# A change to a kernel

A Trainium2 kernel in Tile. Each change is traced through the code before it is run; then its result is given, and at the end why.

## The inputs

From the reference program:

~~~python
D_MODEL = 2048
BATCH = 1
SEQ = 256
DEPTH = 2
GRID_W = 64
HEAD_DIM = 128
N_HEADS = 16
N_KV = 4
GROUP = N_HEADS // N_KV
Q_WIDTH = N_HEADS * HEAD_DIM
KV_WIDTH = N_KV * HEAD_DIM
AXIS_DIM = HEAD_DIM // 2
ROPE_THETA = 10000.0
Q_BLOCK = 128
N_FOURIER_GROUPS = 4
FOURIER_GROUP_DIM = 256
F_WIDTH = N_FOURIER_GROUPS * FOURIER_GROUP_DIM
IN_WIDTH = Q_WIDTH + 2 * KV_WIDTH + F_WIDTH
N_BRANCHES = 2
MEM_TOKENS = 256
X_HEADS = 4
X_HEAD_DIM = 128
X_WIDTH = X_HEADS * X_HEAD_DIM
D_FF = 5632
CONV_WIDTH = 3
EPS = 1e-6
kernel_name = "hybrid_gqa_fourier_memxattn_convffn_encoder"
_drawn_inputs = setup_inputs
def setup_inputs(seed: int = 0) -> dict:
    key = jax.random.key(seed)
    ks = jax.random.split(key, 24)
    L = DEPTH
    def dense(k, shape, fan_in):
        return jax.random.normal(k, shape, jnp.float32) * (fan_in ** -0.5)
    def gain(k, shape):
        return 1.0 + 0.02 * jax.random.normal(k, shape, jnp.float32)
    return {
        'x': jax.random.normal(ks[0], (BATCH, SEQ, D_MODEL), jnp.float32),
        'mem': jax.random.normal(ks[1], (BATCH, MEM_TOKENS, D_MODEL), jnp.float32),
        'mix_pre_g': gain(ks[2], (L, D_MODEL)),
        'w_in': dense(ks[3], (L, D_MODEL, IN_WIDTH), D_MODEL),
        'q_norm_g': gain(ks[4], (L, HEAD_DIM)),
        'k_norm_g': gain(ks[5], (L, HEAD_DIM)),
        'w_attn_o': dense(ks[6], (L, Q_WIDTH, D_MODEL), Q_WIDTH),
        'w_four_o': dense(ks[7], (L, F_WIDTH, D_MODEL), F_WIDTH),
        'w_gate': dense(ks[8], (L, D_MODEL, N_BRANCHES * D_MODEL), D_MODEL),
        'b_gate': 0.01 * jax.random.normal(ks[9], (L, N_BRANCHES * D_MODEL), jnp.float32),
        'w_mix_o': dense(ks[10], (L, D_MODEL, D_MODEL), D_MODEL),
        'mix_post_g': gain(ks[11], (L, D_MODEL)),
        'xa_pre_g': gain(ks[12], (L, D_MODEL)),
        'mem_norm_g': gain(ks[13], (L, D_MODEL)),
        'w_xq': dense(ks[14], (L, D_MODEL, X_WIDTH), D_MODEL),
        'w_xkv': dense(ks[15], (L, D_MODEL, 2 * X_WIDTH), D_MODEL),
        'w_xo': dense(ks[16], (L, X_WIDTH, D_MODEL), X_WIDTH),
        'xa_post_g': gain(ks[17], (L, D_MODEL)),
        'ffn_pre_g': gain(ks[18], (L, D_MODEL)),
        'w_up': dense(ks[19], (L, D_MODEL, 2 * D_FF), D_MODEL),
        'conv_w': dense(ks[20], (L, CONV_WIDTH, 2 * D_FF), CONV_WIDTH),
        'conv_b': 0.01 * jax.random.normal(ks[21], (L, 2 * D_FF), jnp.float32),
        'w_down': dense(ks[22], (L, D_FF, D_MODEL), D_FF),
        'ffn_post_g': gain(ks[23], (L, D_MODEL)),
    }
def setup_inputs(seed=0):
    import zlib
    import numpy as np
    out = dict(_drawn_inputs(seed))
    spreads = {}
    factors = {'q_norm_g': 8.0,
     'k_norm_g': 8.0,
     'b_gate': 8.0,
     'mix_post_g': 2.939,
     'xa_pre_g': 3.614,
     'xa_post_g': 3.38,
     'ffn_pre_g': 2.933,
     'conv_b': 6.088,
     'ffn_post_g': 4.243}
    for name, (base, spread) in spreads.items():
        noise = np.random.default_rng([zlib.crc32(name.encode()), seed]).standard_normal(out[name].shape)
        drawn = base * np.exp(spread * noise) if base else spread * noise
        out[name] = __import__('jax').numpy.asarray(drawn.astype(out[name].dtype))
    for name, factor in factors.items():
        out[name] = (out[name] * factor).astype(out[name].dtype)
    return out
~~~

## The kernel

This version passes the check below.

~~~python
from contextlib import ExitStack
import numpy as np
import concourse.bass as bass
import concourse.tile as tile
from concourse import mybir
from concourse._compat import with_exitstack
F32 = mybir.dt.float32
F32R = mybir.dt.float32r
AF = mybir.ActivationFunctionType
ALU = mybir.AluOpType
AX = mybir.AxisListType
PSUM = bass.MemoryType.PSUM
P = 128
D = 2048
T = 256
L = 2
KT = D // P
NH = 16
NKV = 4
GRP = NH // NKV
DFF = 5632
NQ = 4
QK = DFF // P // NQ
EPS = 1e-6
UW = 2048
HW = 1024
O_MIXPRE, O_MIXPOST, O_XAPRE, O_MEMG, O_XAPOST, O_FFNPRE, O_FFNPOST = range(0, 112, 16)
O_BG, O_CW0, O_CW1, O_CW2, O_CB, O_QG, O_KG, NPAR = 112, 144, 232, 320, 408, 496, 497, 498
C_ID, C_COS, C_SIN, NCON = 0, 128, 384, 640
C_T1, C_CC, C_SC, NDFT = 0, 512, 1024, 1536
@with_exitstack
def encoder(ctx: ExitStack, tc: tile.TileContext, t, out):
    nc = tc.nc
    def pool(name, bufs=1, **kw):
        return ctx.enter_context(tc.tile_pool(name=name, bufs=bufs, **kw))
    cp = pool("const")
    big = pool("big")
    wp = pool("weights", 2)
    t1 = pool("tmp1", 5)
    t2 = pool("tmp2", 5)
    sm = pool("small", 4)
    ps_mm = pool("ps_mm", 4, space=PSUM)
    ps_sc = pool("ps_sc", 2, space=PSUM)
    ps_pt = pool("ps_pt", 1, space=PSUM)
    ps_pv = pool("ps_pv", 1, space=PSUM)
    ones = cp.tile([P, P], F32, tag="ones", name="ones")
    nc.vector.memset(ones, 1.0)
    eps_t = cp.tile([P, 1], F32, tag="eps", name="eps_t")
    nc.vector.memset(eps_t, EPS)
    zero_t = cp.tile([P, 2], F32, tag="zero", name="zero_t")
    nc.vector.memset(zero_t, 0.0)
    con = cp.tile([P, NCON], F32, tag="con", name="con")
    ident = con[:, C_ID : C_ID + P]
    cos_t = con[:, C_COS : C_COS + T]
    sin_t = con[:, C_SIN : C_SIN + T]
    pars = [cp.tile([P, NPAR], F32, tag=f"par{l}", name=f"par{l}") for l in range(L)]
    X = big.tile([P, KT, T], F32, tag="X", name="X")
    def load_x(k, n):
        nc.sync.dma_start(X[:, k : k + n], t["x"][:, k * T : (k + n) * T].rearrange("p (k n) -> p k n", k=n))
    def tmp1(name, dt=F32):
        return t1.tile([P, T], dt, tag="t1", name=name)
    def tmp2(name, dt=F32):
        return t2.tile([P, 2, T], dt, tag="t2", name=name)
    def psum(name):
        return ps_mm.tile([P, 512], F32, tag="mm", name=name)
    def psum_pv(name):
        return ps_pv.tile([P, 512], F32, tag="pv", name=name)
    def psum_pt(name):
        return ps_pt.tile([P, 512], F32, tag="pt", name=name)
    def load(src, n=UW, loads=1):
        w = wp.tile([P, UW], F32, tag="w32", name="w32")
        m = n // loads
        for c in range(0, n, m):
            nc.sync.dma_start(w[:, c : c + m], src[:, c : c + m])
        return w
    class Unit:
        def __init__(self, src, n=UW, w=None):
            self.n = n
            self.w = load(src, n) if w is None else w
            self.parts = []
        def split(self, pieces=None):
            for c in range(HW * len(self.parts), self.n, HW):
                if pieces == 0:
                    break
                pieces = pieces and pieces - 1
                m = min(HW, self.n - c)
                hi = wp.tile([P, HW], F32R, tag="whi", name="whi", bufs=4)
                nc.scalar.copy(hi[:, :m], self.w[:, c : c + m])
                lo = wp.tile([P, HW], F32R, tag="wlo", name="wlo", bufs=4)
                nc.vector.tensor_sub(lo[:, :m], self.w[:, c : c + m], hi[:, :m].bitcast(F32))
                self.parts.append((hi, lo))
        def __call__(self, col, width=P):
            hi, lo = self.parts[col // HW]
            c = col % HW
            return hi[:, c : c + width], lo[:, c : c + width]
    def unit(src, n=UW):
        w = Unit(src, n)
        w.split()
        return w
    def block(ps, w, col, a, first, last):
        hi, lo = w(col)
        nc.tensor.matmul(ps, hi, a, start=first, stop=False, skip_group_check=True)
        nc.tensor.matmul(ps[:, :T], lo, a[:, 0:T], start=False, stop=last, skip_group_check=True)
    def block_merged(ps, w, col, a, first, last):
        hi, lo = w(col)
        for i, (x, y) in enumerate(((hi, a[:, :T]), (hi, a[:, T:]), (lo, a[:, :T]))):
            nc.tensor.matmul(ps[:, :T], x, y, start=first and i == 0, stop=last and i == 2)
    def flat(a, kt):
        return a[:, kt].rearrange("p s n -> p (s n)")
    def ws_chunk(src, A, nkt, name="ws", blk=block, between=None):
        w = unit(src, nkt * P)
        ps = psum(name)
        for k in range(nkt):
            blk(ps, w, k * P, flat(A, k), k == 0, k == nkt - 1)
            if k == 8 and between is not None:
                between()
        return ps
    def ko_ws(src, A, dst):
        w = Unit(src[0])
        w.split(1)
        yield
        w.split()
        yield
        pss = [psum(f"ko{j}") for j in range(4)]
        for g in range(4):
            ahead = unit(src[g + 1]) if g < 3 else None
            yield
            for k in range(4):
                kt = 4 * g + k
                for j in range(4):
                    block_merged(pss[j], w, k * 512 + j * P, flat(A, kt), kt == 0, kt == KT - 1)
            w = ahead
            if g == 3:
                for j in range(4):
                    nc.scalar.copy(dst[j], pss[j][:, :T])
            yield
    def ko_as(src, A, pss, w0=None):
        w = Unit(src[0], w=w0)
        w.split(1)
        yield
        w.split()
        yield
        pss += [psum(f"as{j}") for j in range(2)]
        for g in range(4):
            ahead = unit(src[g + 1]) if g < 3 else None
            yield
            for k in range(4):
                kt = 4 * g + k
                hi, lo = w(k * 512, 512)
                for j in range(2):
                    ah = A[:, kt, 0, j * P : (j + 1) * P]
                    al = A[:, kt, 1, j * P : (j + 1) * P]
                    nc.tensor.matmul(pss[j], ah, hi, start=kt == 0, stop=False)
                    nc.tensor.matmul(pss[j], ah, lo, start=False, stop=False)
                    nc.tensor.matmul(pss[j], al, hi, start=False, stop=kt == KT - 1)
            w = ahead
            yield
    def run(gen):
        for _ in gen:
            pass
    def merge(ps, dst):
        b = tmp1("half")
        nc.scalar.copy(b, ps[:, T : 2 * T])
        nc.vector.tensor_add(dst, ps[:, :T], b)
    def split(src, dst):
        nc.scalar.copy(dst[:, 0], src)
        nc.vector.tensor_sub(dst[:, 1], src, dst[:, 0].bitcast(F32))
    def scaled_split(src, gain, dst):
        nc.scalar.activation(dst[:, 0], src, AF.Copy, scale=gain)
        return nc.vector.scalar_tensor_tensor(
            out=dst[:, 1], in0=src, scalar=gain, in1=dst[:, 0].bitcast(F32), op0=ALU.mult, op1=ALU.subtract
        )
    class Sums:
        def __init__(self, name, ps, ahead):
            self.acc = sm.tile([P, 2, T], F32, tag="acc", name=name, bufs=2)
            self.ps = ps
            self.ahead = ahead
            self.n = self.seen = 0
            self.waiting = []
        def add(self, src):
            pair = len(src.shape) == 3
            if self.n < 2 and not (self.n and pair):
                sq = self.acc if pair else self.acc[:, self.n]
            else:
                sq = tmp2("sq") if pair else tmp1("sq1")
            nc.scalar.activation(sq, src, AF.Square)
            if 1 < self.n < self.ahead:
                acc = self.acc if pair else self.acc[:, self.n % 2]
                nc.gpsimd.tensor_add(acc, acc, sq)
            self.n += 2 if pair else 1
            if self.n == self.ahead:
                nc.gpsimd.tensor_add(self.acc[:, 0], self.acc[:, 0], self.acc[:, 1])
                self.waiting.append((self.acc[:, 0], self.n))
            elif self.n > self.ahead:
                self.waiting += [(sq[:, 0], 1), (sq[:, 1], 1)] if pair else [(sq, 1)]
        def flush(self):
            if self.seen == 0 and self.waiting:
                nc.tensor.matmul(self.ps[:, 0:2], ones, zero_t, start=True, stop=False, skip_group_check=True)
            for a, n in self.waiting:
                self.seen += n
                for j in range(2):
                    nc.tensor.matmul(
                        self.ps[:, j : j + 1],
                        a[:, j * P : (j + 1) * P],
                        ones[:, 0:1],
                        start=False,
                        stop=self.seen == KT,
                        skip_group_check=True,
                    )
            self.waiting = []
    def rstd(ps):
        s = sm.tile([P, 2], F32, tag="std_t", name="std_t")
        root = nc.scalar.activation(s, ps[:, 0:2], AF.Sqrt, scale=1.0 / D, bias=eps_t)
        r = sm.tile([P, 2], F32, tag="rstd_t", name="rstd_t")
        nc.vector.reciprocal(r, s)
        return r, root
    def spread(r, ps):
        n = r.shape[1]
        for j in range(n):
            dg = sm.tile([P, P], F32, tag="dg", name="dg", bufs=2)
            i = nc.vector.tensor_scalar_mul(dg, ident, r[:, j : j + 1])
            nc.tensor.matmul(ps[:, j * P : (j + 1) * P], ones, dg, start=True, stop=True, skip_group_check=True)
        return i
    def rsqrt(v, name):
        shape = list(v.shape)
        r = sm.tile(shape, F32, tag=f"{name}_r", name="r", bufs=1)
        nc.scalar.activation(r, v, AF.Sqrt)
        nc.vector.reciprocal(r, r)
        a = sm.tile(shape, F32, tag=f"{name}_a", name="a", bufs=1)
        nc.vector.scalar_tensor_tensor(out=a, in0=v, scalar=-0.5, in1=r, op0=ALU.mult, op1=ALU.mult)
        nc.vector.tensor_mul(a, a, r)
        nc.vector.scalar_tensor_tensor(out=r, in0=a, scalar=1.5, in1=r, op0=ALU.add, op1=ALU.mult)
        return r
    def sqrt_ahead(src):
        j = sm.tile([P, 1], F32, tag="junk", name="junk")
        nc.scalar.activation(j, src, AF.Sqrt)
    class Pre:
        def __init__(self, sums):
            self.sums = sums
        def tokens(self, eps=False):
            self.sums.flush()
            self.t, _ = rstd(self.sums.ps)
            if eps:
                self.et = sm.tile([P, 2], F32, tag="et", name="et", bufs=2)
                nc.vector.tensor_scalar(
                    self.et, self.sums.ps[:, 0:2], EPS / D, EPS * EPS, op0=ALU.mult, op1=ALU.add
                )
        def everywhere(self):
            ps = self.sums.ps
            spread(self.t, ps[:, T:])
            self.b = sm.tile([P, T], F32, tag="rb", name="rb", bufs=1)
            nc.scalar.copy(self.b, ps[:, T:])
    def post_pre(y, ysum, gains, A, feed, fill=None):
        if fill is not None:
            next(fill)
        if feed is not None:
            next(feed)
        ysum.flush()
        ps = ysum.ps
        rt, root = rstd(ps)
        diag = spread(rt, ps[:, T:])
        if fill is not None:
            next(fill)
        if A is not None:
            sums = Sums("acc_pre", psum_pt("ps_pre"), KT)
        R = ps[:, T:]
        for k in range(0, KT, 2):
            for i in range(2 if k == 0 and A is not None else 1):
                kk = slice(i, i + 1) if k == 0 and A is not None else slice(k, k + 2)
                m = kk.stop - kk.start
                d = tmp2("dx")
                nc.vector.tensor_mul(d[:, :m], y[:, kk], R[:, None, :].to_broadcast([P, m, T]))
                on_pool = k > 0 if A is not None else k % 8 != 2 and k != 14
                (nc.gpsimd if on_pool else nc.vector).tensor_add(X[:, kk], X[:, kk], d[:, :m])
                if k == 0 and i == 0:
                    R = tmp1("rb_post")
                    nc.scalar.copy(R, ps[:, T:])
                if A is not None:
                    for c in range(kk.start, kk.stop):
                        lo = scaled_split(X[:, c], gains[c], A[:, c])
                        if c == 0 or c % 4 == 1 or c % 4 == 3:
                            with tc.issue_after(lo.ins):
                                next(feed)
            if A is not None:
                if k >= 4:
                    sums.add(X[:, k - 4 : k - 2])
                if k == 6 and fill is not None:
                    run(fill)
            else:
                nc.sync.dma_start(out[:, k * T : (k + 2) * T].rearrange("p (k n) -> p k n", k=2), X[:, k : k + 2])
        if A is not None:
            for k in (KT - 4, KT - 2):
                sums.add(X[:, k : k + 2])
        return None if A is None else Pre(sums)
    def att_scores(q, k, qs):
        sc = ps_sc.tile([P, 2, T], F32, tag="sc", name="sc")
        for j in range(2):
            nc.tensor.matmul(sc[:, j], q[:, j * P : (j + 1) * P], k, start=True, stop=True)
        mx = sm.tile([P, 2], F32, tag="mx", name="mx")
        nc.vector.tensor_reduce(mx, sc, axis=AX.X, op=ALU.max)
        nb = sm.tile([P, 2], F32, tag="nb", name="nb")
        nc.vector.scalar_tensor_tensor(out=nb, in0=mx, scalar=-1.0, in1=qs, op0=ALU.mult, op1=ALU.mult)
        e = tmp2("e")
        su = sm.tile([P, 2], F32, tag="su", name="su")
        for j in range(2):
            nc.scalar.activation(
                e[:, j], sc[:, j], AF.Exp, scale=qs[:, j : j + 1], bias=nb[:, j : j + 1], accum_out=su[:, j : j + 1]
            )
        ri = sm.tile([P, 2], F32, tag="ri", name="ri")
        nc.vector.reciprocal(ri, su)
        for j in range(2):
            nc.vector.tensor_scalar_mul(e[:, j], e[:, j], ri[:, j : j + 1])
        return e
    def att_out(h, e, v, o):
        pt = psum_pt("pt").rearrange("p (k n) -> p k n", k=2)
        for kt in range(2):
            for j in range(2):
                nc.tensor.transpose(pt[:, kt, j * P : (j + 1) * P], e[:, j, kt * P : (kt + 1) * P], ident)
        et = tmp2("et")
        nc.scalar.copy(et, pt)
        pv = psum_pv("pv")
        for kt in range(2):
            nc.tensor.matmul(pv[:, :T], v(kt), et[:, kt], start=kt == 0, stop=kt == 1)
        nc.scalar.copy(o[:, h, 0], pv[:, :T])
        nc.vector.tensor_sub(o[:, h, 1], pv[:, :T], o[:, h, 0].bitcast(F32))
    def gains_of(p_, g0):
        return [p_[:, g0 + k : g0 + k + 1] for k in range(KT)]
    def operand(name):
        return big.tile([P, KT, 2, T], F32R, tag="A", name=name)
    sqrt_ahead(eps_t)
    par = pars[0]
    nc.sync.dma_start(par[:, :O_MIXPOST], t["par"][0][:, :O_MIXPOST])
    load_x(0, 2)
    w0 = load(t["w_vu"][0, 0, 0], loads=2)
    load_x(2, 2)
    nc.sync.dma_start(par[:, O_MIXPOST:], t["par"][0][:, O_MIXPOST:])
    A = operand("A_mix")
    pss_v = []
    feed = ko_as(t["w_vu"][0, 0], A, pss_v, w0)
    gains = gains_of(par, O_MIXPRE)
    sums = Sums("acc_x", psum_pt("ps_pre"), KT)
    for k in range(KT):
        if k % 4 == 0 and k < 12:
            load_x(k + 4, 4)
        scaled_split(X[:, k], gains[k], A[:, k])
        if k == 1:
            next(feed)
            next(feed)
        if k % 2:
            sums.add(X[:, k - 1 : k + 1])
            next(feed)
    nc.sync.dma_start(con, t["con"])
    pre = Pre(sums)
    for l in range(1, L):
        nc.sync.dma_start(pars[l], t["par"][l])
    rm_b = rm_t = None
    for l in range(L):
        qkvu = big.tile([P, 32, T], F32, tag="C", name="qkvu")
        q_r, k_r = qkvu[:, 0:16], qkvu[:, 16:20]
        v_s = qkvu[:, 20:24].rearrange("p (k a) n -> p k (a n)", k=2)
        u_s = qkvu[:, 24:32].rearrange("p (k a) n -> p k (a n)", k=2)
        hb = sm.tile([P, 2 * KT], F32, tag="hb", name="hb", bufs=1)
        nc.vector.tensor_scalar_mul(hb, par[:, O_BG : O_BG + 2 * KT], 0.5)
        def token_major(pss, dst):
            for j in range(2):
                nc.scalar.activation(dst(j), pss[j], AF.Copy, scale=pre.t[:, j : j + 1])
        pss = []
        feed = ko_as(t["w_vu"][l, 1], A, pss)
        for _ in range(4):
            next(feed)
        pre.tokens(True)
        token_major(pss_v, lambda j: v_s[:, j])
        run(feed)
        token_major(pss, lambda j: u_s[:, j, 0:512])
        pss = []
        run(ko_as(t["w_vu"][l, 2], A, pss))
        pre.everywhere()
        token_major(pss, lambda j: u_s[:, j, 512:1024])
        def rope(raw, g, dst):
            x2 = tmp2("x2")
            for a, b in ((0, 32), (32, 0), (64, 96), (96, 64)):
                nc.scalar.activation(x2[a : a + 32], raw[b : b + 32], AF.Copy, scale=par[b : b + 32, g : g + 1])
            nc.vector.scalar_tensor_tensor(
                out=dst, in0=raw, scalar=par[:, g : g + 1], in1=cos_t[:, None, :].to_broadcast([P, 2, T]),
                op0=ALU.mult, op1=ALU.mult,
            )
            nc.vector.tensor_mul(x2, x2, sin_t[:, None, :].to_broadcast([P, 2, T]))
            nc.vector.tensor_add(dst, dst, x2)
        def heads(w, i, n, g, dst):
            raw = tmp2("raw")
            for j in range(2):
                merge(ws_chunk(w[j], A, KT, name="qk"), raw[:, j])
                if j == 0:
                    yield
            sq = tmp2("hsq")
            nc.scalar.activation(sq, raw, AF.Square)
            rope(raw, g, dst)
            yield
            ps = psum_pv("ps_h")
            for a in range(2):
                for j in range(2):
                    nc.tensor.matmul(
                        ps[:, 2 * a + j : 2 * a + j + 1],
                        sq[:, a, j * P : (j + 1) * P],
                        ones[:, 0:1],
                        start=True,
                        stop=True,
                    )
            nc.vector.scalar_tensor_tensor(
                out=n[:, i : i + 2],
                in0=ps[:, 0:4].rearrange("p (a j) -> p a j", a=2),
                scalar=1.0 / P,
                in1=pre.et[:, None, :].to_broadcast([P, 2, 2]),
                op0=ALU.mult,
                op1=ALU.add,
            )
        kn = sm.tile([P, NKV, 2], F32, tag="kn", name="kn", bufs=1)
        qs = sm.tile([P, NH, 2], F32, tag="qs", name="qs", bufs=1)
        pairs = [(j, kn, O_KG, k_r, 0) for j in range(0, NKV, 2)] + [(j, qs, O_QG, q_r, NKV) for j in range(0, NH, 2)]
        before = None
        for j, n, g, dst, w0 in pairs:
            this = heads([t["w_qk"][l, w0 + j + i] for i in range(2)], j, n, g, dst[:, j : j + 2])
            next(this)
            if before is not None:
                run(before)
            next(this)
            before = this
            if n is qs and j == 0:
                kn = rsqrt(kn, "kn")
            if n is qs and j in (2, 4):
                i = j - 2
                ps = psum_pt("ps_kn")
                spread(kn[:, i : i + 2].rearrange("p a j -> p (a j)"), ps)
                kk = k_r[:, i : i + 2]
                nc.vector.tensor_mul(kk, kk, ps.rearrange("p (a n) -> p a n", a=2))
        dft = wp.tile([P, UW], F32, tag="w32", name="dft")
        nc.sync.dma_start(dft[:, :NDFT], t["dft"])
        dft_s = dft[:, C_T1 : C_T1 + 2 * T].rearrange("p (k n) -> p k n", k=2)
        dft_c = dft[:, C_CC : C_CC + 2 * T].rearrange("p (k n) -> p k n", k=2)
        dft_n = dft[:, C_SC : C_SC + 2 * T].rearrange("p (k n) -> p k n", k=2)
        F = big.tile([P, 8, 2, T], F32R, tag="F", name="F")
        def tokens(g):
            ab = tmp2("ab")
            ps = psum("dft1")
            for c in range(2):
                for k in range(2):
                    nc.tensor.matmul(
                        ps[:, c * T : (c + 1) * T],
                        u_s[:, k, (2 * g + c) * P : (2 * g + c + 1) * P],
                        dft_s[:, k],
                        start=k == 0,
                        stop=k == 1,
                    )
            nc.scalar.copy(ab.rearrange("p a n -> p (a n)"), ps)
            return ab
        def channels(g, ab):
            for m in range(2):
                ps = psum("dft2")
                for lo, hi, tab2 in ((0, 129, dft_c), (129, 256, dft_n)):
                    for k in range(2):
                        nc.tensor.matmul(
                            ps[:, lo:hi],
                            tab2[:, k, m * P : (m + 1) * P],
                            ab[:, k, lo:hi],
                            start=k == 0,
                            stop=k == 1,
                        )
                even = tmp1("even")
                nc.scalar.copy(even[:, :129], ps[:, :129])
                f = tmp1("f")
                nc.vector.tensor_sub(f[:, 1:128], even[:, 1:128], ps[:, 129:256])
                nc.vector.tensor_add(f[:, 255:128:-1], even[:, 1:128], ps[:, 129:256])
                nc.vector.tensor_copy(f[:, 0:129:128], even[:, 0:129:128])
                split(f, F[:, 2 * g + m])
        ab = [tokens(0)]
        run(before)
        for g in range(1, 4):
            ab.append(tokens(g))
            channels(g - 1, ab[g - 1])
        qs = rsqrt(qs, "qs")
        nc.vector.tensor_scalar_mul(qs, qs, float(P) ** -0.5)
        channels(3, ab[3])
        O = big.tile([P, NH, 2, T], F32R, tag="B", name="O")
        e = [None] * (NH + 1)
        for h in range(NH + 1):
            if h < NH:
                e[h] = att_scores(q_r[:, h], k_r[:, h // GRP], qs[:, h])
            if h:
                j = (h - 1) // GRP
                att_out(h - 1, e[h - 1], lambda kt, j=j: v_s[:, kt, j * P : (j + 1) * P], O)
        M = big.tile([P, KT, 2, T], F32R, tag="C", name="M")
        fw = None
        for c in range(KT):
            gate = []
            for b in range(2):
                g = tmp1("gate")
                merge(ws_chunk(t["w_g"][l, 2 * c + b], A, KT, name="g"), g)
                nc.vector.tensor_mul(g, g, pre.b)
                gate.append(g)
                nc.scalar.activation(g, g, AF.Tanh, scale=0.5, bias=hb[:, b * KT + c : b * KT + c + 1])
            if c % 2 == 0:
                fw = unit(t["w_fo"][l, c // 2])
            ps = psum("f")
            for k in range(8):
                block(ps, fw, (c % 2) * 1024 + k * P, flat(F, k), k == 0, k == 7)
            f = tmp1("fo")
            merge(ps, f)
            nc.vector.scalar_tensor_tensor(out=gate[1], in0=gate[1], scalar=1.0, in1=f, op0=ALU.add, op1=ALU.mult)
            a = tmp1("ao")
            merge(ws_chunk(t["w_ao"][l, c], O, KT, name="a"), a)
            nc.vector.scalar_tensor_tensor(out=gate[0], in0=gate[0], scalar=1.0, in1=a, op0=ALU.add, op1=ALU.mult)
            nc.vector.tensor_add(gate[0], gate[0], gate[1])
            scaled_split(gate[0], 0.5, M[:, c])
        def projected(src, A_in, nkt, per, g_post, between=None):
            y = big.tile([P, KT, T], F32, tag="F", name="y")
            ysum = Sums("acc_y", psum_pv("ps_post"), KT - 4 if per > 1 else KT - 2)
            gains = gains_of(par, g_post)
            raw = None
            for c0 in range(0, KT, per):
                w = unit(src[c0 // per], per * nkt * P)
                for i in range(per):
                    c = c0 + i
                    ps = psum("y")
                    whole = per > 1 or c == KT - 1
                    for k in range(nkt):
                        (block_merged if whole else block)(
                            ps, w, (i * nkt + k) * P, flat(A_in, k), k == 0, k == nkt - 1
                        )
                        if c == KT - 1 and k == 8:
                            ysum.flush()
                    if whole:
                        ysum.add(ps[:, :T])
                        nc.vector.tensor_scalar_mul(y[:, c], ps[:, :T], gains[c])
                    else:
                        if raw is None:
                            raw = tmp2("yraw")
                        r = raw[:, c % 2]
                        merge(ps, r)
                        nc.scalar.activation(y[:, c], r, AF.Copy, scale=gains[c])
                        if c == KT - 2:
                            ysum.add(r)
                        elif c % 2:
                            ysum.add(raw)
                            raw = None
                    if c == 1:
                        sqrt_ahead(ysum.acc[:, 0, 0:1])
                    if between is not None:
                        between(c)
            return y, ysum
        MA = big.tile([P, KT, 2, T], F32R, tag="B", name="MA")
        msum = Sums("acc_m", psum_pt("ps_m"), KT) if l == 0 else None
        held = []
        def memory(c, MA, p_, msum=None):
            if c % 2 == 0:
                m = tmp2("m")
                nc.sync.dma_start(m, t["mem"][:, c * T : (c + 2) * T].rearrange("p (k n) -> p k n", k=2))
                held[:] = [m]
                if msum is not None:
                    msum.add(m)
            scaled_split(held[0][:, c % 2], p_[:, O_MEMG + c : O_MEMG + c + 1], MA[:, c])
        y, ysum = projected(t["w_mo"][l], M, KT, 1, O_MIXPOST, lambda c: memory(c, MA, par, msum))
        if l == 0:
            ps = msum.ps
            msum.flush()
            r, _ = rstd(ps)
            rm_t = cp.tile([P, 2], F32, tag="rm_t", name="rm_t")
            nc.vector.tensor_copy(rm_t, r)
            spread(rm_t, ps[:, T:])
            rm_b = cp.tile([P, T], F32, tag="rm_b", name="rm_b")
            nc.scalar.copy(rm_b, ps[:, T:])
        xb = big.tile([P, 16, T], F32, tag="C", name="xb")
        qx, kx = xb[:, 0:4], xb[:, 4:8]
        vx = xb[:, 8:12].rearrange("p (k a) n -> p k (a n)", k=2)
        def memory_key(src, MA, dst):
            w = unit(src)
            yield
            ps = psum_pt("kx")
            for k in range(KT):
                block(ps, w, k * P, flat(MA, k), k == 0, k == KT - 1)
            yield
            merge(ps, dst)
            nc.vector.tensor_mul(dst, dst, rm_b)
        A = operand("A_xa")
        feed = ko_ws(t["w_xq"][l], A, [qx[:, j] for j in range(4)])
        pre = post_pre(y, ysum, gains_of(par, O_XAPRE), A, feed, memory_key(t["w_xk"][l, 1 if l else 0], MA, kx[:, 1 if l else 0]))
        for j in range(2 if l else 1, 4):
            run(memory_key(t["w_xk"][l, j], MA, kx[:, j]))
        if l:
            nc.scalar.copy(kx[:, 0], kx_next)
        pre.tokens()
        qsx = sm.tile([P, 2], F32, tag="qsx", name="qsx")
        nc.vector.tensor_scalar_mul(qsx, pre.t, float(P) ** -0.5)
        ex = [att_scores(qx[:, h], kx[:, h], qsx) for h in range(4)]
        pss = []
        run(ko_as(t["w_xv"][l], MA, pss))
        for j in range(2):
            nc.scalar.activation(vx[:, j], pss[j], AF.Copy, scale=rm_t[:, j : j + 1])
        OX = big.tile([P, 4, 2, T], F32R, tag="A", name="OX")
        for h in range(4):
            att_out(h, ex[h], lambda kt, h=h: vx[:, kt, h * P : (h + 1) * P], OX)
        y, ysum = projected(t["w_xo"][l], OX, 4, 4, O_XAPOST)
        A = operand("A_ff")
        first = [tmp2("up0"), tmp2("up1")]
        first = [first[j // 2][:, j % 2] for j in range(4)]
        feed = ko_ws(t["w_up_ko"][l], A, first)
        pre = post_pre(y, ysum, gains_of(par, O_FFNPRE), A, feed)
        def conv(u, c, name):
            nc.vector.tensor_mul(u, u, pre.b)
            r = tmp1(name)
            nc.scalar.activation(
                r, u, AF.Identity, scale=par[:, O_CW1 + c : O_CW1 + c + 1], bias=par[:, O_CB + c : O_CB + c + 1]
            )
            nc.vector.scalar_tensor_tensor(
                out=r[:, 1:T], in0=u[:, 0 : T - 1], scalar=par[:, O_CW0 + c : O_CW0 + c + 1], in1=r[:, 1:T],
                op0=ALU.mult, op1=ALU.add,
            )
            nc.vector.scalar_tensor_tensor(
                out=r[:, 0 : T - 1], in0=u[:, 1:T], scalar=par[:, O_CW2 + c : O_CW2 + c + 1], in1=r[:, 0 : T - 1],
                op0=ALU.mult, op1=ALU.add,
            )
            return r
        NC = DFF // P
        G = [None] * NQ
        def up(c):
            qt, i = divmod(c, QK)
            if i == 0:
                G[qt] = big.tile([P, QK, 2, T], F32R, tag="C" if qt % 2 == 0 else "B", name="G")
            r = []
            for b in range(2):
                if c < 2:
                    u = first[2 * c + b]
                else:
                    u = tmp1("u")
                    ps = third[b] if c == 2 else ws_chunk(t["w_up"][l, 2 * (c - 2) + b], A, KT, name="up")
                    merge(ps, u)
                r.append(conv(u, b * NC + c, "cv"))
            nc.scalar.activation(r[0], r[0], AF.Gelu_apprx_tanh)
            nc.vector.tensor_mul(r[0], r[0], r[1])
            split(r[0], G[qt][:, i])
        third = [ws_chunk(t["w_up"][l, 0], A, KT, name="up")]
        pre.tokens()
        third.append(ws_chunk(t["w_up"][l, 1], A, KT, name="up"))
        pre.everywhere()
        MA_next = None
        AHEAD = 1
        done = 0
        y = None
        for qt in range(NQ):
            until = min(NC, (qt + 1) * QK + (AHEAD if qt + 1 < NQ else 0))
            for c in range(done, until):
                up(c)
            done = until
            if qt == 0:
                y = big.tile([P, KT, T], F32, tag="F", name="yf")
            if qt == NQ - 1:
                ysum = Sums("acc_f", psum_pv("ps_post"), KT - 2)
                gains = gains_of(par, O_FFNPOST)
            for c in range(KT):
                last = qt == NQ - 1 and c == KT - 1
                ps = ws_chunk(
                    t["w_dn"][l, qt, c], G[qt], QK, "dn", block_merged if last else block, ysum.flush if last else None
                )
                if qt == 0:
                    merge(ps, y[:, c])
                elif last:
                    nc.vector.tensor_add(y[:, c], y[:, c], ps[:, :T])
                else:
                    nc.vector.tensor_add(y[:, c], y[:, c], ps[:, :T])
                    nc.vector.tensor_add(y[:, c], y[:, c], ps[:, T:])
                if qt == NQ - 1:
                    if l + 1 < L:
                        if c == 0:
                            MA_next = big.tile([P, KT, 2, T], F32R, tag="C", name="MA_next")
                        memory(c, MA_next, pars[l + 1])
                    if c == 3:
                        sqrt_ahead(ysum.acc[:, 0, 0:1])
                    if c >= KT - 2:
                        ysum.add(y[:, c])
                        nc.scalar.activation(y[:, c], y[:, c], AF.Copy, scale=gains[c])
                    elif c % 2:
                        ysum.add(y[:, c - 1 : c + 1])
                        for i in (c - 1, c):
                            nc.scalar.activation(y[:, i], y[:, i], AF.Copy, scale=gains[i])
        if l + 1 < L:
            A = operand("A_mix")
            pss_v = []
            feed = ko_as(t["w_vu"][l + 1, 0], A, pss_v)
            kx_next = cp.tile([P, T], F32, tag="kx_next", name="kx_next")
            fill = memory_key(t["w_xk"][l + 1, 0], MA_next, kx_next)
            pre = post_pre(y, ysum, gains_of(pars[l + 1], O_MIXPRE), A, feed, fill)
            par = pars[l + 1]
        else:
            post_pre(y, ysum, None, None, None)
def _units(w, order, k0, nk):
    k, n = w.shape
    v = w.reshape(k // P, P, n // P, P)[k0 : k0 + nk]
    v = v.transpose(2, 1, 0, 3)
    if order is not None:
        v = v[order]
    return np.ascontiguousarray(v).reshape(v.shape[0], P, nk * P)
def _packed(w, nk, per):
    u = _units(w, None, 0, nk)
    return np.ascontiguousarray(u.reshape(-1, per, P, nk * P).transpose(0, 2, 1, 3)).reshape(-1, P, per * nk * P)
def _outer(w):
    k, n = w.shape
    v = w.reshape(4, 4, P, n // 512, 512).transpose(3, 0, 2, 1, 4)
    return np.ascontiguousarray(v).reshape(n // 512, 4, P, 2048)
def _cols(v):
    return np.ascontiguousarray(v.reshape(-1, P).T)
def _fm(x):
    return np.ascontiguousarray(x.T.reshape(KT, P, T).transpose(1, 0, 2)).reshape(P, KT * T)
def _constants():
    c = np.zeros((P, NCON), np.float32)
    d = np.zeros((P, NDFT), np.float32)
    c[:, C_ID : C_ID + P] = np.eye(P, dtype=np.float32)
    inv = (1.0 / (np.float32(10000.0) ** (np.arange(0, 64, 2, dtype=np.float32) / np.float32(64)))).astype(np.float32)
    tok = np.arange(T)
    pos = np.stack([tok // 64, tok % 64]).astype(np.float32)
    for half in range(2):
        ang = (inv[:, None] * pos[half][None, :]).astype(np.float32).astype(np.float64)
        for part in range(2):
            p0 = half * 64 + part * 32
            c[p0 : p0 + 32, C_COS : C_COS + T] = np.cos(ang)
            c[p0 : p0 + 32, C_SIN : C_SIN + T] = np.sin(ang) * (-1.0 if part == 0 else 1.0)
    n = np.arange(T)
    ang = 2.0 * np.pi * ((n[:, None] * n[None, :]) % T) / T
    s = np.concatenate([np.cos(ang)[:, :129], np.sin(ang)[:, 1:128]], axis=1)
    for col, m in ((C_T1, s), (C_CC, np.cos(ang) / T), (C_SC, np.sin(ang) / T)):
        d[:, col : col + 2 * T] = m.reshape(2, P, T).transpose(1, 0, 2).reshape(P, 2 * T)
    return c, d
def _layout(i):
    NC = DFF // P
    a = {"x": _fm(i["x"][0]), "mem": _fm(i["mem"][0])}
    a["con"], a["dft"] = _constants()
    par = np.zeros((L, P, NPAR), np.float32)
    st = {k: [] for k in ("w_vu", "w_qk", "w_g", "w_fo", "w_ao", "w_mo", "w_xk", "w_xv", "w_xq", "w_xo", "w_up_ko", "w_up", "w_dn")}
    pairs = [b * NC + c for c in range(NC) for b in range(2)]
    for l in range(L):
        for o, n in (
            (O_MIXPRE, "mix_pre_g"), (O_MIXPOST, "mix_post_g"), (O_XAPRE, "xa_pre_g"), (O_MEMG, "mem_norm_g"),
            (O_XAPOST, "xa_post_g"), (O_FFNPRE, "ffn_pre_g"), (O_FFNPOST, "ffn_post_g"), (O_BG, "b_gate"),
            (O_CB, "conv_b"), (O_QG, "q_norm_g"), (O_KG, "k_norm_g"),
        ):
            v = _cols(i[n][l])
            par[l, :, o : o + v.shape[1]] = v
        for j, o in enumerate((O_CW0, O_CW1, O_CW2)):
            par[l, :, o : o + 2 * NC] = _cols(i["conv_w"][l, j])
        w = i["w_in"][l]
        st["w_vu"].append(_outer(w[:, 2560:]))
        st["w_qk"].append(_units(w[:, :2560], list(range(16, 20)) + list(range(16)), 0, KT))
        st["w_g"].append(_units(i["w_gate"][l], [b * KT + c for c in range(KT) for b in range(2)], 0, KT))
        st["w_fo"].append(_packed(i["w_four_o"][l], 8, 2))
        st["w_ao"].append(_units(i["w_attn_o"][l], None, 0, KT))
        st["w_mo"].append(_units(i["w_mix_o"][l], None, 0, KT))
        st["w_xk"].append(_units(i["w_xkv"][l][:, :512], None, 0, KT))
        st["w_xv"].append(_outer(i["w_xkv"][l][:, 512:])[0])
        st["w_xq"].append(_outer(i["w_xq"][l])[0])
        st["w_xo"].append(_packed(i["w_xo"][l], 4, 4))
        w = i["w_up"][l]
        first = np.concatenate([w[:, c * P : (c + 1) * P] for c in pairs[:4]], axis=1)
        st["w_up_ko"].append(_outer(first)[0])
        st["w_up"].append(_units(w, pairs[4:], 0, KT))
        st["w_dn"].append(np.stack([_units(i["w_down"][l], None, q * QK, QK) for q in range(NQ)]))
    a["par"] = par
    for k, v in st.items():
        a[k] = np.stack(v)
    return a
def kernel(**inputs):
    import concourse.bacc as bacc
    from concourse.bass_utils import run_bass_kernel_spmd
    arrays = _layout({k: np.asarray(v) for k, v in inputs.items()})
    nc = bacc.Bacc("TRN2", target_bir_lowering=False, num_devices=1)
    t = {
        k: nc.dram_tensor(f"in_{k}", v.shape, mybir.dt.from_np(v.dtype), kind="ExternalInput").ap()
        for k, v in arrays.items()
    }
    out = nc.dram_tensor("out", (P, KT * T), F32, kind="ExternalOutput").ap()
    with tile.TileContext(nc) as tc:
        encoder(tc, t, out)
    r = run_bass_kernel_spmd(nc, [{f"in_{k}": v for k, v in arrays.items()}], core_ids=[0])
    got = r.results[0]["out"]
    return np.ascontiguousarray(got.reshape(P, KT, T).transpose(1, 0, 2).reshape(D, T).T).reshape(1, T, D)
~~~

## The check

Each version is built for the chip and then run in the instruction-level simulator with its race detector on. The run must end, and the outputs must be finite and agree with the reference within bounds. A version can fail by a data race, a semaphore race, a deadlock, NaN or inf, wrong values, a read of memory that it has not written, or a refusal by the build. The simulator fills memory that was never written with NaN and refuses most reads of bytes that still belong to an earlier tile. Tile gives a tile its slot at its first write; tiles of one tag take their slots in the order in which the code first writes them, while other ready work may be reordered; a deadlock over slots is found when the kernel is built. The race detector takes semaphore waits and drains, with what follows from them, as order. Queue order serves between TensorE's matmuls and transposes, except in the row-tile case below; on another engine it does not order a compute instruction's write after an earlier compute instruction's read, whatever the distance. It also counts as data races, when nothing orders them, two engines on one PSUM bank and 32-partition quadrant, reads included; two matmuls from different row tiles of one tiling mode into one bank and quadrant; and two Pool instructions in which different Q7 cores both read or both write the same 16 partitions, the cores being counted from each operand's start partition. A wait on an engine's compute instruction covers its earlier compute instructions. Most reads of SBUF or PSUM bytes last written under another tensor's name are refused, padding included.

## Change 1, to the kernel above

~~~diff
--- before.py
+++ after.py
@@ -67,27 +67,22 @@
         return ps_pv.tile([P, 512], F32, tag="pv", name=name)
     def psum_pt(name):
         return ps_pt.tile([P, 512], F32, tag="pt", name=name)
-    def load(src, n=UW, loads=1):
-        w = wp.tile([P, UW], F32, tag="w32", name="w32")
-        m = n // loads
-        for c in range(0, n, m):
-            nc.sync.dma_start(w[:, c : c + m], src[:, c : c + m])
+    def load(src, n=HW):
+        w = wp.tile([P, HW], F32, tag="w32", name="w32", bufs=6)
+        nc.sync.dma_start(w[:, :n], src)
         return w
     class Unit:
-        def __init__(self, src, n=UW, w=None):
-            self.n = n
-            self.w = load(src, n) if w is None else w
+        def __init__(self, src, n=UW):
+            self.cuts = [(c, min(HW, n - c)) for c in range(0, n, HW)]
+            self.loaded = [load(src[:, c : c + m], m) for c, m in self.cuts]
             self.parts = []
-        def split(self, pieces=None):
-            for c in range(HW * len(self.parts), self.n, HW):
-                if pieces == 0:
-                    break
-                pieces = pieces and pieces - 1
-                m = min(HW, self.n - c)
-                hi = wp.tile([P, HW], F32R, tag="whi", name="whi", bufs=4)
-                nc.scalar.copy(hi[:, :m], self.w[:, c : c + m])
-                lo = wp.tile([P, HW], F32R, tag="wlo", name="wlo", bufs=4)
-                nc.vector.tensor_sub(lo[:, :m], self.w[:, c : c + m], hi[:, :m].bitcast(F32))
+        def split(self, pieces=2):
+            i = len(self.parts)
+            for (_, m), w in list(zip(self.cuts, self.loaded))[i : i + pieces]:
+                hi = wp.tile([P, HW], F32R, tag="whi", name="whi", bufs=3)
+                nc.scalar.copy(hi[:, :m], w[:, :m])
+                lo = wp.tile([P, HW], F32R, tag="wlo", name="wlo", bufs=3)
+                nc.vector.tensor_sub(lo[:, :m], w[:, :m], hi[:, :m].bitcast(F32))
                 self.parts.append((hi, lo))
         def __call__(self, col, width=P):
             hi, lo = self.parts[col // HW]
@@ -135,7 +130,7 @@
                     nc.scalar.copy(dst[j], pss[j][:, :T])
             yield
     def ko_as(src, A, pss, w0=None):
-        w = Unit(src[0], w=w0)
+        w = w0 or Unit(src[0])
         w.split(1)
         yield
         w.split()
@@ -172,7 +167,7 @@
         )
     class Sums:
         def __init__(self, name, ps, ahead):
-            self.acc = sm.tile([P, 2, T], F32, tag="acc", name=name, bufs=2)
+            self.acc = sm.tile([P, 2, T], F32, tag="acc", name=name, bufs=1)
             self.ps = ps
             self.ahead = ahead
             self.n = self.seen = 0
@@ -331,7 +326,7 @@
     par = pars[0]
     nc.sync.dma_start(par[:, :O_MIXPOST], t["par"][0][:, :O_MIXPOST])
     load_x(0, 2)
-    w0 = load(t["w_vu"][0, 0, 0], loads=2)
+    w0 = Unit(t["w_vu"][0, 0, 0])
     load_x(2, 2)
     nc.sync.dma_start(par[:, O_MIXPOST:], t["par"][0][:, O_MIXPOST:])
     A = operand("A_mix")
@@ -433,11 +428,10 @@
                 spread(kn[:, i : i + 2].rearrange("p a j -> p (a j)"), ps)
                 kk = k_r[:, i : i + 2]
                 nc.vector.tensor_mul(kk, kk, ps.rearrange("p (a n) -> p a n", a=2))
-        dft = wp.tile([P, UW], F32, tag="w32", name="dft")
-        nc.sync.dma_start(dft[:, :NDFT], t["dft"])
-        dft_s = dft[:, C_T1 : C_T1 + 2 * T].rearrange("p (k n) -> p k n", k=2)
-        dft_c = dft[:, C_CC : C_CC + 2 * T].rearrange("p (k n) -> p k n", k=2)
-        dft_n = dft[:, C_SC : C_SC + 2 * T].rearrange("p (k n) -> p k n", k=2)
+        dft_s, dft_t = load(t["dft"][:, C_T1:C_CC], 2 * T), load(t["dft"][:, C_CC:NDFT], 4 * T)
+        dft_s = dft_s[:, : 2 * T].rearrange("p (k n) -> p k n", k=2)
+        dft_c = dft_t[:, : 2 * T].rearrange("p (k n) -> p k n", k=2)
+        dft_n = dft_t[:, 2 * T :].rearrange("p (k n) -> p k n", k=2)
         F = big.tile([P, 8, 2, T], F32R, tag="F", name="F")
         def tokens(g):
             ab = tmp2("ab")
~~~

### Trace

1. The hunks, in order.
 - `load`: tag `w32` goes from two [P,2048] tiles to six [P,1024] tiles, with one DMA each.
 - `Unit`: holds a list of cuts and a list of loaded tiles. `split(pieces=2)` cuts tags `whi` and `wlo` from 4 to 3 slots.
 - `ko_as`: `w0` is now a Unit.
 - `Sums`: tag `acc` goes from `bufs=2` to `bufs=1`.
 - Prologue: `w0 = Unit(t["w_vu"][0, 0, 0])`.
 - `dft`: now two w32 tiles.

2. Space per partition. w32 goes from 2×8192 = 16384 to 6×4096 = 24576 bytes. whi and wlo together go from 8×4096 to 6×4096, which saves 8192. acc saves 2048. The net is 2048 bytes less, so no space refusal comes from this.

3. Shapes in `load` and `Unit`. For n=2048 the cuts are (0,1024) and (1024,1024). For n=11·128=1408 they are (0,1024) and (1024,384), and `w[:, :n]` matches `src[:, c : c + m]`. `split(1)` makes part 0. The next `split()` has i=1, and the slice [1:3] yields part 1 only. `__call__` still indexes `self.parts[col // HW]`. `w0 or Unit(...)` is safe, since Unit defines neither `__len__` nor `__bool__`.

4. dft. `C_T1:C_CC` is 512 columns = 2·T, and `C_CC:NDFT` is 1024 = 4·T, a full tile. `dft_c` takes columns 0:512 and `dft_n` 512:1024 of it. Every column read was written by its DMA. The two tiles stay until `channels(3)`, and `run(before)` there only does the head statistics, so no w32 tile is needed meanwhile.

5. Do three whi slots suffice in `ko_as` and `ko_ws`? Number the parts p0, p1, and so on. At g=0, p2 takes the third slot and p3 needs p0 released, which means the matmuls with kt=0 and 1. In `post_pre` that ahead step runs at c=1, when A[0] and A[1] are already written. At c=5, p5 needs p2, used with kt=4 and 5; A[4] and A[5] are written by then. The last ahead, at c=13, follows the same pattern with kt=12 and 13. `tc.issue_after(lo.ins)` only puts feed instructions behind `lo`, never the reverse. This holds.

6. With `fill` present: `memory_key` takes two whi, and the feed's `split(1)` takes the third. The feed's part 1 needs the key's part 0, whose matmuls are traced by the second `next(fill)` and need only MA and the pt bank. No cycle arises.

7. Gate loop: `fw` lives over two c trips. At odd c, its part 1 holds one slot while `w_g` needs two parts at a time; two slots remain. fw's part 0 is released by the even trip. Slots come from a free pool, so this closes.

8. Now `acc` with one slot. Which Sums overlap? acc_x is consumed by `pre.tokens(True)` before acc_m or acc_y is written. In `post_pre`, `ysum.flush()` precedes the writes of acc_pre. In layer 0, however, `msum = Sums("acc_m", ...)` is fed through `between` inside `projected(t["w_mo"][l], ...)`, which has its own `ysum = Sums("acc_y", ...)`. Both are alive together.

9. First writes. At c=0, `per` is 1 and c is even, so no `ysum.add` happens. Then `between(0)` calls `memory`, and `msum.add(m)` has n=0 and a pair, so `sq = self.acc` and Square writes acc_m. acc_m takes the only slot. At c=1, `ysum.add(raw)` has n=0 and wants to write acc_y directly. That needs acc_m released.

10. When is acc_m released? Its last readers are the matmuls of `msum.flush()`, which need `self.n == self.ahead` = KT = 16, so all eight m pairs, c=0 to 14, must have been added. Question: can msum finish while acc_y waits? The code order of the flush, after `projected`, is not itself a bar, since other ready work may go ahead. What counts is whether the m tiles can get slots.

11. m, yraw and the `sq` pairs all share tag t2 with 5 slots, first written in code order. Run by hand with acc_y blocked:
 - c=0: yraw0 is written, m0 is squared into acc_m and later released.
 - c=1: Square(yraw0) goes to acc_y and blocks. yraw0 stays held: 1 slot.
 - c=2: yraw1, m2, and msum's sq, which Pool adds to acc_m and releases.
 - c=3: `ysum.add(raw)` has n=2, so `sq = tmp2("sq")` is written. Its `nc.gpsimd.tensor_add(acc, acc, sq)` must follow acc_y's first write, so sq1 stays: 2 held. yraw1 itself can go.
 - c=5: sq2 held, 3.
 - c=7: sq3 held, 4. One slot is left.

12. A tighter look at c=8: yraw4 takes the last slot at its first merge. It is needed until its Square at c=9. Before that, m8 must have its t2 slot, since its first write precedes that of the c=9 sq. No slot is free: yraw0, sq1, sq2, sq3 and yraw4 hold all five. So the block is met already at m8.

13. Correction to the urge to count on yraw4 leaving: its reader is the Square into the c=9 `sq`, also a t2 tile, ordered after m8. It cannot leave. m8 waits for a t2 slot; the held t2 tiles wait, directly or through the order, for acc_y; acc_y waits for acc_m's release; acc_m waits for m8 to m14. The cycle closes.

14. Does any escape exist? A different engine order does not help: first writes in one tag keep code order, and acc_m precedes acc_y. Pool can go on with msum adds for c=2, 4 and 6 only. `sqrt_ahead(ysum.acc[:, 0, 0:1])` merely joins the waiters.

15. Remaining places: in the FFN's last quarter `memory(c, MA_next, pars[l + 1])` passes no msum, so only acc_f is alive. Layer 1's `w_mo` has msum None. Those two are sound with one slot.

16. Weighing: the weight path with six half-size loads and three split slots holds, and the space shrinks. The single `acc` slot makes layer 0's memory sum and post-norm sum exclude each other, while the five t2 slots cannot carry the waiting tiles through sixteen trips. This is a slot cycle on every schedule, and the build is expected to find it as a deadlock.

Verdict before the run: it deadlocks (chance of passing: 4 in 100).

### Result

The version deadlocked.

~~~text
DeadlockException: Deadlock detected!
Tile acc_y_5307 (needed by I-5412, InstActivation from kernel.py::181) is waiting for a slot of tag 'acc' of pool 'small' (bufs=1); all of that tag's slots are held by acc_m_5304.
Tile sq_5691 (needed by I-5692, InstActivation from kernel.py::181) is waiting for a slot of tag 't2' of pool 'tmp2' (bufs=5); all of that tag's slots are held by m_5689, sq_5523, sq_5634, yraw_5353, yraw_5684.
Tile y_5984 (needed by I-5985, InstMatmult from kernel.py::97) is waiting for a slot of tag 'mm' of pool 'ps_mm' (bufs=4); all of that tag's slots are held by y_5762, y_5819, y_5873, y_5930.
Tile whi_6037 (needed by I-6038, InstTensorCopy from kernel.py::83) is waiting for a slot of tag 'whi' (without tag= or offset=, a tile's tag is its name) of pool 'weights' (bufs=3); all of that tag's slots are held by whi_5976, whi_5980, whi_6033.
Tile w32_6236 (needed by I-6237, InstDMACopy from kernel.py::72) is waiting for a slot of tag 'w32' (without tag= or offset=, a tile's tag is its name) of pool 'weights' (bufs=6); all of that tag's slots are held by w32_6031, w32_6084, w32_6086, w32_6144, w32_6146, w32_6234.
If the tiles on a line above must be live at the same time, raise bufs= for their tag or give some of them another tag.
  line 772, in kernel: with tile.TileContext(nc) as tc:
~~~

## Trying a fix

Steps 8, 9 and 13 found this cycle: `acc_y_5307` waits for tag `acc` with `bufs=1`, held by `acc_m_5304`. The `t2` line shows it closing earlier than step 12 says, likely at c=6, where `sq_5691` finds all five slots held. The two live sums need two slots.

~~~diff
--- before.py
+++ after.py
@@ -168,5 +168,5 @@
     class Sums:
         def __init__(self, name, ps, ahead):
-            self.acc = sm.tile([P, 2, T], F32, tag="acc", name=name, bufs=1)
+            self.acc = sm.tile([P, 2, T], F32, tag="acc", name=name, bufs=2)
             self.ps = ps
             self.ahead = ahead
~~~

With two slots, `acc_y` is written beside `acc_m`, so the yraw and sq tiles drain and the m tiles reach c=14. The slot costs 2048 bytes: the total returns to that of the passing kernel, 8192 more for w32 against 8192 less for whi and wlo. The risk is a cycle over the three split slots that this deadlock hid. Steps 5 to 7 hold, and the mm, whi and w32 lines read as work queued behind `acc_y`, so a pass is likely. Chance of passing: 93 in 100.

The patched version passed the check.

The pass confirms that two `acc` slots suffice and that the three `whi` and `wlo` slots and six `w32` slots schedule and fit together; no hunk ran alone, and the patched version was not run on a chip. The patch cures the fault. It gives up the 2048 bytes saved on `acc`.

"Steps 5 to 7 hold" says too much: in step 5, the last `ahead` comes at c=9.

## Why change 1 failed

The rule that decides the case is that a tile takes its slot at its first write, and that first writes of one tag keep code order. It comes from the check's text. Before the change `bufs=2` gave each of layer 0's two sums its own slot, so neither waited for the other.

The mm, whi and w32 lines are most likely queues behind the blocked `t2` tiles.

On a chip. The build stops while the instructions are being ordered, so no program exists and nothing reaches a chip.

The trace in hindsight. The verdict was right. Steps 9 to 13 decided it.

Step 11, "c=7: sq3 held, 4. One slot is left": false. At c=6 yraw0, sq1, sq2, the fourth trip pair's yraw and its m tile already fill all five. Step 12, "the block is met already at m8": the block is msum's own square at c=6, and the step's holder list is false too, as two sq, two yraw and one m tile hold the slots. Step 13, "It cannot leave": false of yraw4, which never gets a slot; and acc_m already waits for the square of c=6's m tile, not only for m8 to m14. Step 14, msum adds "for c=2, 4 and 6 only": only 2 and 4 fit.

Step 5, "The last ahead, at c=13": in `post_pre` the last real ahead comes at c=9, its second part freed by kt=8 and 9; at c=13 `ahead` is None.

Step 4, "The two tiles stay until `channels(3)`": true of `dft_t` only. The last reader of the `dft_s` tile is `tokens(3)`, which comes before `channels(2)`. The step's conclusion does not change.

Values in the failing version were not run.

To carry over. When `bufs` of an accumulator tag is cut, list every pair of accumulators alive at once, including those fed through a callback inside another's loop, and count which shared temporaries wait on the second one's first write.
